# A change to a kernel

A Trainium2 kernel in Tile. Each change is traced through the code before it is run; then its result is given, and at the end why.

## The inputs

From the reference program:

~~~python
D_MODEL = 1024
BATCH = 1
SEQ = 256
DEPTH = 2
N_MIXERS = 2
N_CONV_LAYERS = (DEPTH + N_MIXERS - 1) // N_MIXERS
N_ATTN_LAYERS = DEPTH // N_MIXERS
CONV_WIDTH = 3
N_HEADS = 16
N_KV_HEADS = 4
HEAD_DIM = D_MODEL // N_HEADS
GROUP = N_HEADS // N_KV_HEADS
WINDOW = 128
BLOCK = 128
NEG_INF = -1e30
N_BUCKETS = 32
MAX_DISTANCE = 128
PEER_HEADS = 8
N_KEYS = 128
N_EXPERTS = N_KEYS * N_KEYS
PEER_TOPK = 16
QUERY_DIM = 256
SUB_DIM = QUERY_DIM // 2
PEER_CHUNK = 128
RMS_EPS = 1e-6
kernel_name = "hybrid_conv_swa_peer_encoder"
_drawn_inputs = setup_inputs
def setup_inputs(seed: int = 0) -> dict:
    key = jax.random.key(seed)
    ks = jax.random.split(key, 20)
    D = D_MODEL
    nrm = lambda k, shape, scale: jax.random.normal(k, shape, jnp.float32) * scale
    qkv_cols = (N_HEADS + 2 * N_KV_HEADS) * HEAD_DIM
    return {
        "x": nrm(ks[0], (BATCH, SEQ, D), 1.0),
        "conv_norm_g": 1.0 + nrm(ks[1], (N_CONV_LAYERS, D), 0.02),
        "conv_w_in": nrm(ks[2], (N_CONV_LAYERS, D, 3 * D), D ** -0.5),
        "conv_w": nrm(ks[3], (N_CONV_LAYERS, CONV_WIDTH, D), CONV_WIDTH ** -0.5),
        "conv_w_out": nrm(ks[4], (N_CONV_LAYERS, D, D), D ** -0.5),
        "attn_norm_g": 1.0 + nrm(ks[5], (N_ATTN_LAYERS, D), 0.02),
        "attn_w_qkv": nrm(ks[6], (N_ATTN_LAYERS, D, qkv_cols), D ** -0.5),
        "attn_sink": nrm(ks[7], (N_ATTN_LAYERS, N_HEADS), 0.5),
        "attn_w_o": nrm(ks[8], (N_ATTN_LAYERS, N_HEADS * HEAD_DIM, D), (N_HEADS * HEAD_DIM) ** -0.5),
        "rel_bias": nrm(ks[9], (N_BUCKETS, N_HEADS), 0.1),
        "ffn_norm_g": 1.0 + nrm(ks[10], (DEPTH, D), 0.02),
        "peer_w_q": nrm(ks[11], (DEPTH, D, PEER_HEADS * QUERY_DIM), D ** -0.5),
        "peer_subkeys": nrm(ks[12], (DEPTH, PEER_HEADS, 2, N_KEYS, SUB_DIM), SUB_DIM ** -0.5),
        "peer_u": nrm(ks[13], (DEPTH, N_EXPERTS, D), D ** -0.5),
        "peer_v": nrm(ks[14], (DEPTH, N_EXPERTS, D), D ** -0.5),
        "final_norm_g": 1.0 + nrm(ks[15], (D,), 0.02),
    }
def setup_inputs(seed=0):
    import zlib
    import numpy as np
    out = dict(_drawn_inputs(seed))
    spreads = {}
    factors = {'attn_norm_g': 8.0,
     'attn_sink': 8.0,
     'rel_bias': 7.997,
     'ffn_norm_g': 8.0,
     'peer_w_q': 3.693,
     'peer_subkeys': 3.701,
     'peer_u': 4.061,
     'peer_v': 3.651,
     'final_norm_g': 2.877}
    for name, (base, spread) in spreads.items():
        noise = np.random.default_rng([zlib.crc32(name.encode()), seed]).standard_normal(out[name].shape)
        drawn = base * np.exp(spread * noise) if base else spread * noise
        out[name] = __import__('jax').numpy.asarray(drawn.astype(out[name].dtype))
    for name, factor in factors.items():
        out[name] = (out[name] * factor).astype(out[name].dtype)
    return out
~~~

## The kernel

This version passes the check below. Parts that the changes do not touch are left out, as marked.

~~~python
from collections import deque
from contextlib import ExitStack
import concourse.bass as bass
import concourse.tile as tile
from concourse import mybir
from concourse._compat import with_exitstack
F32 = mybir.dt.float32
F32R = mybir.dt.float32r
BF16 = mybir.dt.bfloat16
I32 = mybir.dt.int32
U32 = mybir.dt.uint32
AF = mybir.ActivationFunctionType
ALU = mybir.AluOpType
AX = mybir.AxisListType
P = 128
T = 256
D = 1024
NT = T // P
KC = D // P
HEADS = 16
HD = 64
TOPK = 16
PH = 8
NSUB = 2 * PH
HALF = 64
EPS = 1e-6
LOW = -3.4e38
NEG = -1e30
SET, SETS, MAIN, LINE = 32, 4, 160, 16
FAR = (36, 64, 84)
FIRST, SPREAD, WARM = 20.0, 2.6, (6, 2, 2, 2, 4, 2)
class Background:
    def __init__(self, tc):
        self.tc = tc
        self.steps = deque()
        self.behind = None
        self.left = self.credit = 0.0
        self.calls = 1
    def plan(self, cost, calls):
        self.left, self.calls, self.credit = cost, calls, 0.0
    def cost(self):
        return sum(step[0] for step in self.steps)
    def add(self, cost, f, *a):
        self.steps.append((cost, f, a))
    def pump(self):
        self.credit += self.left / max(self.calls, 1)
        self.calls -= 1
        while self.steps and (self.credit > 0 or self.steps[0][0] == 0):
            self.step()
        self.credit = min(self.credit, 0.0)
    def step(self):
        cost, f, a = self.steps.popleft()
        self.credit -= cost
        self.left -= cost
        with self.tc.issue_after(self.behind):
            f(*a)
    def drain(self):
        while self.steps:
            self.step()
# ... lines 60 to 80 left out
):
    nc = tc.nc
    V, S, G, PE = nc.vector, nc.scalar, nc.gpsimd, nc.tensor
    const = ctx.enter_context(tc.tile_pool(name="const", bufs=1))
    big = ctx.enter_context(tc.tile_pool(name="big", bufs=1))
    strm = ctx.enter_context(tc.tile_pool(name="strm", bufs=2))
    ps = ctx.enter_context(tc.tile_pool(name="ps", bufs=2, space=bass.MemoryType.PSUM))
    dram = ctx.enter_context(tc.tile_pool(name="dram", bufs=1, space=bass.MemoryType.DRAM))
# ... lines 89 to 91 left out
    def matmul(*a, **k):
        newest[:] = [PE.matmul(*a, **k).ins]
        return newest[0]
    def transpose(*a):
        newest[:] = [PE.transpose(*a).ins]
        return newest[0]
    def in_turn():
        return tc.issue_after(newest[0])
    four = []
    def four_banks(pairs):
        if not four or four[1] != pairs:
            ctx_four.close()
            pool = tc.tile_pool(name="pairs" if pairs else "single", bufs=1, space=bass.MemoryType.PSUM)
            four[:] = [ctx_four.enter_context(pool), pairs]
        return four[0]
    def bank(tag, name):
        if tag == "acc":
            return four_banks(False).tile([P, 512], F32, tag=tag, name=name, bufs=4)
        return ps.tile([P, 512], F32, tag=tag, name=name, bufs=2)
    def two_banks(name):
        return four_banks(True).tile([P, 2, 512], F32, tag="pair", name=name, bufs=2)
    xs = const.tile([P, NT, D], F32, name="xs")
# ... lines 114 to 116 left out
    gain = const.tile([P, 4, KC], F32, name="gain")
    nc.scalar.dma_start(gain, gains)
    ident = const.tile([P, P], F32, name="ident")
    iota2 = const.tile([P, P, 2], BF16, name="iota2")
    iota16 = const.tile([P, TOPK, 2], BF16, name="iota16")
    G.iota(ident, pattern=[[1, P]], base=0, channel_multiplier=-1, allow_small_or_imprecise_dtypes=True)
    with tc.issue_after(V.tensor_scalar(ident, ident, 0.0, None, op0=ALU.is_equal).ins):
        V.tensor_scalar(gain, gain, -1.0 / 256.0, None, op0=ALU.mult)
    G.iota(iota16, pattern=[[1, TOPK], [0, 2]], base=0, channel_multiplier=0, allow_small_or_imprecise_dtypes=True)
    G.iota(iota2, pattern=[[1, P], [0, 2]], base=0, channel_multiplier=0, allow_small_or_imprecise_dtypes=True)
    token = const.tile([P, 1], F32, name="token")
    G.iota(token, pattern=[[0, 1]], base=0, channel_multiplier=1, allow_small_or_imprecise_dtypes=True)
    place_in_set = const.tile([P, 1], F32, name="place_in_set")
    for i in range(P // SET):
        G.iota(place_in_set[SET * i : SET * i + SET], pattern=[[0, 1]], base=0, channel_multiplier=1,
               allow_small_or_imprecise_dtypes=True)
    i1T = const.tile([P, P], BF16, name="i1T")
    i2T = const.tile([P, P], BF16, name="i2T")
    gT = const.tile([P, 3, P], BF16, name="gT")
    stat = const.tile([P, 16], F32, name="stat")
    yb = const.tile([P, T], F32, name="yb")
    far = yb[:, : SETS * 2 * SET].rearrange("p (s k) -> p s k", s=SETS)
    eps = const.tile([P, 1], F32, name="eps")
    V.memset(eps, EPS * D)
    blank = const.tile([P, P], F32, name="blank")
    V.memset(blank, 0.0)
    zeros = blank.bitcast(BF16)
    S.activation(stat[:, 10:11], eps, AF.Square)
    roomy = []
    def split_tile(src, spare=False, pieces=1):
        raw = strm.tile([P, D], F32, tag="raw", name="raw", bufs=4)
        hi = strm.tile([P, D], F32R, tag="hi", name="hi", bufs=3)
        if roomy:
            roomy[0] = not roomy[0]
            spare = roomy[0]
        lo = strm.tile([P, D], F32R, tag="oh2" if spare else "lo", name="lo", bufs=2)
        n = D // pieces
        for c in (slice(n * i, n * i + n) for i in range(pieces)):
            nc.sync.dma_start(raw[:, c], src[:, c])
            bg.rounded = (G.tensor_copy if pieces > 1 else S.copy)(hi[:, c], raw[:, c]).ins
            bg.behind = V.tensor_tensor(lo[:, c], raw[:, c], hi[:, c].bitcast(F32), ALU.subtract).ins
        return hi, lo
    def keep_warm(n):
        b = bank("u", "pwarm")
        for _ in range(n):
            matmul(
                b.rearrange("p (a c) -> p a c", a=2), zeros[:, :P], zeros[:, None, :].to_broadcast([P, 2, 256]),
                start=True, stop=True,
            )
    keep_warm(WARM[0])
    order = [w_in[i] for i in range(3 * KC)] + [w_out[i] for i in range(KC)]
    for layer in range(2):
        if layer == 1:
            order += [w_qk[KC], w_qk[KC + 1], w_qk[0], w_v[0], w_v[1]] + [w_qk[c] for c in range(1, 6)]
            order += [w_o[0], w_qk[6], w_o[1], w_qk[7]] + [w_o[c] for c in range(2, KC)]
        order += [w_q[layer, i] for i in range(NSUB)]
        order += [u[layer, i] for i in range(P)] + [v[layer, i] for i in range(P)]
    order = deque(order)
    ahead = deque()
    evicted = []
    def take(n=2):
        prefetch(n)
        return ahead.popleft()
    def prefetch(n, spare=False, pieces=1):
        while order and len(ahead) < n:
            with ExitStack() as held:
                for ins in evicted:
                    held.enter_context(tc.issue_after(ins))
                ahead.append(split_tile(order.popleft(), spare, pieces))
    def cols_product(dst, w, act, nth=None):
        hi, lo = (a.rearrange("p (k c) -> p k c", k=KC) for a in w)
        if nth == 0:
            turns = [(w, k, n) for w, n in ((hi, 0), (lo, 0), (hi, 1)) for k in range(KC)]
        elif nth == 1:
            turns = [(w, k, n) for w, n in ((hi, 0), (hi, 1), (lo, 0)) for k in range(KC)]
        else:
            turns = [(lo, k, 0) for k in range(KC)] + [(hi, k, n) for k in range(KC) for n in range(2)]
        for i, (w, k, n) in enumerate(turns):
            matmul(dst, w[:, k], act[:, k, T * n : T * n + T], start=(i == 0), stop=(i == 3 * KC - 1))
    def opened(dst, w, act):
        hi, lo = (a.rearrange("p (k c) -> p k c", k=KC) for a in w)
        def run(turns, start=False, stop=False):
            for i, (w, k, n) in enumerate(turns):
                with in_turn():
                    matmul(
                        dst, w[:, k], act[:, k, T * n : T * n + T],
                        start=start and i == 0, stop=stop and i == len(turns) - 1,
                    )
        run([(w, k, 0) for k in range(4) for w in (hi, lo)], start=True)
        yield
        run([(hi, k, 1) for k in range(4)])
        run([(w, k, 0) for k in range(4, KC) for w in (hi, lo)])
        run([(hi, k, 1) for k in range(4, KC)], stop=True)
    chain = []
    def after_chain():
        return tc.issue_after(chain[0]) if chain else ExitStack()
    def narrow(dst, act, nth=1):
        with after_chain():
            cols_product(dst, take(), act, nth)
        chain[:] = newest
    def wide_pair(b, act, between=None):
        pair = [[a.rearrange("p (k c) -> p k c", k=KC) for a in take(2 - i)] for i in range(2)]
        def part(i, low):
            for k in range(KC):
                with after_chain():
                    chain[:] = [
                        matmul(b[:, i, :T], pair[i][1][:, k], act[:, k, :T], start=False, stop=(k == KC - 1))
                        if low else matmul(b[:, i], pair[i][0][:, k], act[:, k], start=(k == 0), stop=False)
                    ]
        part(0, False)
        if between:
            with in_turn():
                between()
        if roomy:
            prefetch(1)
            bg.pump()
        part(1, False)
        if roomy:
            prefetch(2)
        else:
            bg.pump()
        part(0, True)
        prefetch(1)
        part(1, True)
        prefetch(2)
        bg.pump()
    def sum_of_parts(dst, b):
        S.copy(dst, b[:, :, T:])
        V.tensor_tensor(dst, b[:, :, :T], dst, ALU.add)
    def rows_product(acc, w, ah, al, first, between=None):
        hi, lo = w
        cols = [slice(512 * h, 512 * h + 512) for h in range(2)]
        for t in range(NT):
            for h in range(2):
                matmul(acc[t][h], ah[:, P * t : P * t + P], lo[:, cols[h]], start=first, stop=False)
        if between:
            between()
        for t in range(NT):
            for h in range(2):
                matmul(acc[t][h], ah[:, P * t : P * t + P], hi[:, cols[h]], start=False, stop=False)
                matmul(acc[t][h], al[:, P * t : P * t + P], hi[:, cols[h]], start=False, stop=False)
    def last_rows(acc, pairs):
        def one(t, h, c=slice(0, 512), to=None, between=None):
            for n, ((hi, lo), ah, al) in enumerate(pairs):
                for a, b in ((ah, lo), (ah, hi), (al, hi)):
                    if between and n and b is lo:
                        between()
                    ins = matmul(
                        acc[t][h][:, c] if to is None else to, a[:, P * t : P * t + P],
                        b[:, 512 * h + c.start : 512 * h + c.stop],
                        start=to is not None and a is ah and b is pairs[0][0][1],
                        stop=a is al and hi is pairs[-1][0][0],
                    )
            return ins
        return acc, one
    def accumulators(name):
        return [[bank("acc", f"{name}{t}{h}") for h in range(2)] for t in range(NT)]
    def add_to_x(acc, t, h):
        c = slice(512 * h, 512 * h + 512)
        return V.tensor_tensor(xs[:, t, c], acc[t][h], xs[:, t, c], ALU.add).ins
    def room_for_squares():
        return strm.tile([P, 512], BF16, tag="gates", name="squares", bufs=2)
    def squares_of(squares, t, h):
        return S.activation(
            squares, xs[:, t, 512 * h : 512 * h + 512], AF.Square, accum_out=stat[:, 2 * t + h : 2 * t + h + 1]
        ).ins
    def scale(t0, n):
        ss = stat[:, 2 * t0 : 2 * t0 + 2 * n].rearrange("p (t h) -> p t h", h=2)
        m, a, y = (stat[:, i + t0 : i + t0 + n] for i in (4, 6, 8))
        V.scalar_tensor_tensor(m, ss[:, :, 0], eps, ss[:, :, 1], op0=ALU.add, op1=ALU.add)
        V.tensor_scalar(y.bitcast(I32), m.bitcast(I32), -0.5, float(0x5F3759DF), op0=ALU.mult, op1=ALU.add)
        for c in (3.0, 12.0, 768.0):
            if n == 1:
                V.scalar_tensor_tensor(a, y, m, y, op0=ALU.mult, op1=ALU.mult)
            else:
                V.tensor_tensor(a, y, y, ALU.mult)
                V.tensor_tensor(a, a, m, ALU.mult)
            V.scalar_tensor_tensor(y, a, -c, y, op0=ALU.add, op1=ALU.mult)
        return y
    def turned_x(n, xn, last=None, opens=None):
        parts = [(t, h) for t in range(NT) for h in range(2)]
        banks = []
        def turn(i):
            t, h = parts[i]
            banks.append(bank("acc" if t else "g", "ptr").rearrange("p (k c) -> p k c", k=4))
            for j in range(4):
                k = 4 * h + j
                turned = transpose(banks[i][:, j], xs[:, t, P * k : P * k + P], ident)
            for j in range(4):
                k = 4 * h + j
                evicted[:] = [
                    S.activation(xn[:, k, P * t : P * t + P], banks[i][:, j], AF.Copy, scale=gain[:, n, k : k + 1]).ins
                ]
            return turned
        def low(i, j0=0, j1=4):
            t, h = parts[i]
            for j in range(j0, j1):
                k = 4 * h + j
                ins = V.scalar_tensor_tensor(
                    xn[:, k, T + P * t : T + P * t + P], banks[i][:, j], gain[:, n, k : k + 1],
                    xn[:, k, P * t : P * t + P].bitcast(F32), op0=ALU.mult, op1=ALU.subtract,
                ).ins
            return ins
        def turn_by_halves(i):
            t, h = parts[i]
            if i == 0:
                banks.extend(bank("g", "ptr").rearrange("p (k c) -> p k c", k=2) for _ in range(2))
            if h:
                banks.append(bank("acc", "ptr").rearrange("p (k c) -> p k c", k=4))
            for j in range(4):
                k = 4 * h + j
                to = banks[-1][:, j] if h else banks[j // 2][:, j % 2, P * t : P * t + P]
                transpose(to, xs[:, t, P * k : P * k + P], ident)
        def parted(h, t, j):
            k = 4 * h + j
            if h:
                return k, slice(P * t, P * t + P), banks[2 + t][:, j]
            return k, slice(0, T), banks[j // 2][:, j % 2]
        def high_of(h, t=0):
            for j in range(4):
                k, c, b = parted(h, t, j)
                evicted[:] = [S.activation(xn[:, k, c], b, AF.Copy, scale=gain[:, n, k : k + 1]).ins]
        def low_of(h, t=0, j0=0, j1=4):
            for j in range(j0, j1):
                k, c, b = parted(h, t, j)
                V.scalar_tensor_tensor(
                    xn[:, k, T + c.start : T + c.stop], b, gain[:, n, k : k + 1], xn[:, k, c].bitcast(F32),
                    op0=ALU.mult, op1=ALU.subtract,
                )
        if last:
            acc, one = last
            parts = [(t, h) for h in range(2) for t in range(NT)]
            for i in range(2):
                one(*parts[i])
                add_to_x(acc, *parts[i])
            prefetch(1, True)
            turn_by_halves(0)
            one(*parts[2])
            added = add_to_x(acc, *parts[2])
            turn_by_halves(1)
            high_of(0)
            with tc.issue_after(added):
                low_of(0, 0, 0, 3)
            def third():
                with in_turn():
                    turn_by_halves(2)
                high_of(1, 0)
            one(*parts[3], between=third)
            added = add_to_x(acc, *parts[3])
            with tc.issue_after(added):
                low_of(0, 0, 3, 4)
                low_of(1, 0)
            product = opened(opens, ahead.popleft(), xn)
            next(product)
            with in_turn():
                turn_by_halves(3)
            high_of(1, 1)
            low_of(1, 1)
            for _ in product:
                pass
            prefetch(1)
            evicted[:] = [bg.rounded]
        else:
            for i in range(4):
                with tc.issue_after(turn(i)):
                    keep_warm(WARM[1 + i])
                if i < 2:
                    ins = low(i)
            with tc.issue_after(ins):
                prefetch(1, False, 2)
            with tc.issue_after(bg.behind):
                low(2)
                low(3)
            prefetch(2)
        with tc.issue_after(evicted[0] if last else bg.rounded):
            squares = room_for_squares()
            for part in parts:
                squares_of(squares, *part)
        scale(0, NT)
        return xn
    def factors():
        b = bank("g", "pyb")
        for t in range(NT):
            transpose(b[:, P * t : P * t + P], stat[:, 8 + t : 9 + t].to_broadcast([P, P]), ident)
        S.copy(yb, b[:, :T])
    def times_factor(dst, b, n):
        V.tensor_tensor(
            dst, b.rearrange("p (a t) -> p a t", a=n), yb[:, None, :].to_broadcast([P, n, T]), ALU.mult
        )
    class Scratch:
        def __init__(self, tag, name, kb=64):
            self.t = big.tile([P, kb * 256], F32, tag=tag, name=name)
            self.at = 0
        def __call__(self, *shape, dtype=F32):
            n = 1
            for s in shape:
                n *= s
            a = self.t[:, self.at : self.at + n]
            self.at += n
            assert self.at <= self.t.shape[1], self.at
            if dtype != F32:
                a = a.bitcast(dtype)
            names = "abcd"[: len(shape)]
            if len(shape) > 1:
                a = a.rearrange(
                    f"p ({' '.join(names)}) -> p {' '.join(names)}", **dict(zip(names, shape))
                )
            return a
    def conv_mixer(sc):
        cw = sc(KC, 3)
        xn = turned_x(0, big.tile([P, KC, 2 * T], F32R, tag="xa", name="xn"))
        wait_for(nc.gpsimd.dma_start(cw, conv_w).ins, [bg.rounded])
        loaded = load_buckets(sc)
        z = big.tile([P, KC, 2 * T], F32R, tag="HB", name="z")
        ring = [(sc(2, T), sc(T + 2), sc(T)) for _ in range(2)]
        for _, ch, _ in ring:
            V.memset(ch, 0.0)
        def mixed(j, b0, b1):
            cs, ch, y = ring[j % 2]
            if 0 < j < KC - 1:
                sum_of_parts(cs, b0)
                V.tensor_tensor(cs, cs, yb[:, None, :].to_broadcast([P, 2, T]), ALU.mult)
            else:
                times_factor(cs, b0, 2)
            V.tensor_tensor(ch[:, 1 : T + 1], cs[:, 0], cs[:, 1], ALU.mult)
            V.tensor_scalar(y, ch[:, 0:T], cw[:, j, 0:1], None, op0=ALU.mult)
            V.scalar_tensor_tensor(y, ch[:, 1 : T + 1], cw[:, j, 1:2], y, op0=ALU.mult, op1=ALU.add)
            V.scalar_tensor_tensor(y, ch[:, 2 : T + 2], cw[:, j, 2:3], y, op0=ALU.mult, op1=ALU.add)
            V.tensor_tensor(y, y, yb, ALU.mult)
            V.tensor_tensor(y, b1[:, :T], y, ALU.mult)
            S.copy(z[:, j, :T], y)
            V.tensor_tensor(z[:, j, T:], y, z[:, j, :T].bitcast(F32), ALU.subtract)
        for j in range(KC):
            roomy[:] = [True] if 0 < j < KC - 1 else []
            if j == 2:
                bias_rows(*loaded)
                blank_table()
            if j in (2, 4, 6):
                blank_part(nc.gpsimd, bg.behind)
            wide = 0 < j < KC - 1
            b0, b1 = two_banks("pconv") if wide else bank("u", "pconv"), None
            if wide:
                wide_pair(b0, xn, (lambda: (factors(), mixed(*left))) if j == 1 else None)
            else:
                for i in range(2):
                    narrow(b0[:, T * i : T * i + T], xn, 3 * j + i)
            b1 = bank("g", "pgate")
            narrow(b1[:, :T], xn)
            if j == 0:
                left = j, b0, b1
            else:
                mixed(j, b0, b1)
        acc = accumulators("pout")
        for k in range(KC - 2):
            rows_product(acc, take(), z[:, k, :T], z[:, k, T:], k == 0)
            if k in (0, 3):
                blank_part(nc.gpsimd, bg.behind)
        return last_rows(acc, [(take(KC - k), z[:, k, :T], z[:, k, T:]) for k in (KC - 2, KC - 1)])
    table = dram.tile([P, P * P], F32, name="table")
    cells = table.rearrange("p (f o) -> (p f) o", o=1)
    far_tables = [dram.tile([P, P * 2 * SET], F32, name=f"far_table{i}") for i in range(1, SETS)]
    far_cells = [t.rearrange("p (f o) -> (p f) o", o=1) for t in far_tables]
    set_table = dram.tile([P, P * SET], F32, name="set_table")
    set_cells = set_table.rearrange("p (f o) -> (p f) o", o=1)
    ROWS = 2048
    blanked, blanks, group, far_group = [], deque(), ([], [], []), [([], []) for _ in far_tables]
    def wait_for(ins, others):
        for o in others:
            tc.add_manual_dep(
                ins, o.name, mybir.DependencyInfo(mybir.DependencyClass.Sync, mybir.DependencyReason.DATA),
                reason="transfers of one table in turn",
            )
    def blank_table():
        blanked[:] = [bg.behind]
        blanks.extend(table[:, ROWS * i : ROWS * i + ROWS] for i in range(P * P // ROWS))
    def blank_small_tables():
        blanks.extend(set_table[:, ROWS * i : ROWS * i + ROWS] for i in range(P * SET // ROWS))
        for t, at in zip(far_tables, FAR):
            n = 2 * SET * (at - at % 16)
            while n < P * 2 * SET:
                m = ROWS * 3 // 2 if P * 2 * SET - n == ROWS * 3 // 2 else ROWS
                blanks.append(t[:, n : n + m])
                n += m
    def blank_part(queue, *behind):
        dst = blanks.popleft().rearrange("p (a c) -> p a c", c=P)
        ins = queue.dma_start(dst, blank[:, None, :].to_broadcast([P, dst.shape[1], P])).ins
        wait_for(ins, [*blanked, *behind])
        blanked[:] = [ins]
    def additions(group, columns, to, places, gates, earlier, beside=()):
        new = [] if earlier else group[:]
        for k, c in enumerate(columns):
            def one():
                new.append(
                    nc.gpsimd.indirect_dma_start(
                        to, bass.IndirectOffsetOnAxis(ap=places[:, c : c + 1], axis=0), gates[:, c : c + 1], None,
                        compute_op=ALU.add,
                    ).ins
                )
            if earlier and k < 2:
                one()
                wait_for(new[k], earlier)
            else:
                with tc.issue_after(new[0]):
                    one()
            for g in [*beside, *new[:-1]]:
                tc.declare_no_dep(new[-1], g, reason="other cells")
        group[:] = new
    def far_additions(h, i, k0=0, k1=4, behind=()):
        own, other = far_group[i][h % 2], far_group[i][1 - h % 2]
        additions(
            own, range(4 * h + k0, 4 * h + k1), far_cells[i], far[:, 1 + i, :SET].bitcast(U32), far[:, 1 + i, SET:],
            () if k0 else (own[:] if h > 1 else blanked[:]), other,
        )
        for ins in own[k0:]:
            wait_for(ins, behind)
    def set_additions(h):
        additions(
            group[2], range(4 * h, 4 * h + 4), set_cells, far[:, 0, :SET].bitcast(U32), far[:, 0, SET:],
            group[2][:] if h else blanked[:],
        )
    bias_dram = dram.tile([HEADS, 511], F32, name="bias_dram")
    def load_buckets(sc):
        oh = sc(511)[:33]
        rb, row = sc(HEADS)[:33], sc(511)[:HEADS]
        V.memset(rb[32:33], NEG)
        for to, t in ((rb[0:32], relb), (oh, buckets)):
            wait_for(nc.gpsimd.dma_start(to, t).ins, [bg.rounded])
        return oh, rb, row
    def bias_rows(oh, rb, row):
        b = bank("g", "pbias")
        matmul(b[:HEADS, :511], rb, oh, start=True, stop=True)
        V.tensor_scalar(row, b[:HEADS, 510::-1], -1.0, None, op0=ALU.mult)
        nc.gpsimd.dma_start(bias_dram, row)
# ... lines 550 to 562 left out
    def attention(sc, last):
# ... lines 564 to 566 left out
        both = big.tile([P, 2, KC, 2 * T], F32R, tag="HB", name="xo")
        bk = bank("u", "pk")
        xn, o = turned_x(2, both[:, 0], last, bk[:, :T]), both[:, 1]
        ring = [(sc(2, 2, T + 1), sc(2, 2, 2, P), sc(2, 2, 2)) for i in range(3)]
        yq = sc(T)
        def all_values(i, bv):
            hi, lo = (a.rearrange("p (k c) -> p k c", k=4) for a in take())
            for t in range(NT):
                for k in range(4):
                    xh = xn[:, 4 * i + k, P * t : P * t + P]
                    xl = xn[:, 4 * i + k, T + P * t : T + P * t + P]
                    matmul(bv[t][:, :T], xh, lo[:, k], start=(i == 0 and k == 0), stop=False)
                    matmul(bv[t][:, :T], xh, hi[:, k], start=False, stop=False)
                    matmul(bv[t][:, :T], xl, hi[:, k], start=False, stop=(i == 1 and k == 3))
        def queries(c):
            b = bank("acc" if 4 <= c < 6 else "g", "pq")
            cols_product(b[:, :T], take(), xn)
            V.tensor_tensor(qk[:, c], b[:, :T], yq, ALU.mult)
        def scores(c):
            p, _, s = ring[c % 3]
            kc = KC + c // 4
            V.tensor_copy(p[:, :, :, T], sk[:, 2 * c : 2 * c + 2, None].to_broadcast([P, 2, NT]))
            b = [bank("u", "psc").rearrange("p (t k) -> p t k", t=2) for i in range(2)]
            for t in range(NT):
                for i in range(2):
                    r = slice(HD * i, HD * i + HD)
                    matmul(b[i][:, t], qk[r, c, P * t : P * t + P], qk[r, kc], start=True, stop=True)
            for t in range(NT):
                for i in range(2):
                    j0 = 383 - P * (1 - t)
                    h = 2 * c + i
                    V.tensor_tensor_reduce(
                        p[:, i, t, :T], b[i][:, t], bias[:, h, j0 : (j0 - T if j0 >= T else None) : -1],
                        1.0, sk[:, h : h + 1], ALU.add, ALU.min, s[:, 0, i, t : t + 1],
                    )
        def softened(c):
# ... lines 603 to 614 left out
        def turned(c):
            p, pt, _ = ring[c % 3]
            for i in range(2):
                bt = bank("u" if c >= KC - 3 else "g", "ppt").rearrange("p (t k q) -> p t k q", t=2, k=2)
                for t in range(NT):
                    for kt in range(NT):
                        transpose(bt[:, t, kt], p[:, i, t, P * kt : P * kt + P], ident)
                copied[:] = [S.copy(pt[:, i], bt).ins]
        def values(c):
            _, pt, _ = ring[c % 3]
            po = bank("g", "po")
            for t in range(NT):
                for kt in range(NT):
# ... lines 628 to 638 left out
        acc, copied = [], []
        def project(c, between=None):
            if c == 0:
                acc[:] = accumulators("pwo")
            rows_product(acc, take(), o[:, c, :T], o[:, c, T:], c == 0, between)
        def do(f, c, *a):
            with in_turn():
                f(c, *a)
        cols_product(bk[:, T:], take(), xn, 1)
        b0 = bank("u", "pq")
        with in_turn():
            cols_product(b0[:, :T], take(), xn)
        pair = [bank("acc", f"pv{t}") for t in range(NT)]
        all_values(0, pair)
        with in_turn():
            factors()
        with tc.issue_after(evicted[0]):
            copied[:] = [S.activation(stat[:, 10:11], eps, AF.Exp).ins]
        V.tensor_scalar(yq, yb, -1.0 / 8.0, None, op0=ALU.mult)
# ... lines 658 to 685 left out
    def peer(layer, last, meanwhile):
        sc = Scratch("HB", f"route{layer}")
        sk = sc(NSUB, P)
        with tc.issue_after(blanked[-1]):
            loaded = nc.gpsimd.dma_start(sk, subk[layer]).ins
        bq = bank("u", "pq")
        xr = turned_x(1 + 2 * layer, big.tile([P, KC, 2 * T], F32R, tag="HA", name=f"xr{layer}"), last, bq[:, :T])
        xn = big.tile([P, KC, 2 * T], F32R, tag="xa", name="xn")
# ... lines 694 to 696 left out
        sc.at = 32 * T
        scores.append(sc(NSUB, P))
        sv, si = sc(NT, NSUB, TOPK), sc(NT, NSUB, TOPK, dtype=U32)
        sib = sc(NSUB * TOPK).bitcast(BF16).rearrange("p (n k d) -> p n k d", n=NSUB, d=2)
# ... lines 701 to 713 left out
        def normed(k):
            w = whole[(k // 2) % 2]
            c = slice(k, k + 2)
            V.tensor_tensor(w, xr[:, c, :T].bitcast(F32), xr[:, c, T:].bitcast(F32), ALU.add)
            V.tensor_tensor(w, w, yb[:, None, :].to_broadcast([P, 2, T]), ALU.mult)
            S.copy(xn[:, c, :T], w)
            V.tensor_tensor(xn[:, c, T:], w, xn[:, c, :T].bitcast(F32), ALU.subtract)
        def best16(vals, idx, src, spare):
            V.max(vals[:, 0:8], src)
            V.max_index(idx[:, 0:8], vals[:, 0:8], src)
            V.match_replace(spare, vals[:, 0:8], src, LOW)
            V.max(vals[:, 8:16], spare)
            V.max_index(idx[:, 8:16], vals[:, 8:16], spare)
        def side(t, c):
            turn[0] += 1
            best16(sv[:, t, c], si[:, t, c], scores[t][:, c], rest[turn[0] % 4])
        def candidates(t, h0, h1):
            n = h1 - h0
            s = sv[:, t, 2 * h0 : 2 * h1].rearrange("p (h s) k -> p h s k", s=2)
            a, b = s[:, :, 0], s[:, :, 1]
            to = cand[:, h0:h1]
            V.tensor_tensor(
                to[:, :, 0:2].rearrange("p h r c -> p h (r c)"), b, a[:, :, 0:1].to_broadcast([P, n, TOPK]), ALU.add
            )
            V.tensor_tensor(
                to[:, :, 2:9],
                a[:, :, 1:8, None].to_broadcast([P, n, 7, 8]),
                b[:, :, None, 0:8].to_broadcast([P, n, 7, 8]),
                ALU.add,
            )
            V.tensor_tensor(to[:, :, 9], a[:, :, 8:16], b[:, :, 0:1].to_broadcast([P, n, 8]), ALU.add)
        def pick(t, h):
            best16(tv[:, h], tp[:, h], cand[:, h].rearrange("p r c -> p (r c)"), crest[h % 2])
        def decode(t, h0, h1):
            c = slice(TOPK * h0, TOPK * h1)
            flat = tp[:, h0:h1].rearrange("p h k -> p (h k)")
            r, o, rf, of, by = (a[:, c] for a in (line, col, linef, colf, beyond))
# ... lines 751 to 760 left out
        def lookup(t, s, h0, h1):
            n, c = TOPK * (h1 - h0), slice(TOPK * h0, TOPK * h1)
            if s == 0:
                V.tensor_copy(
# ... lines 765 to 776 left out
        def total(t, s, h0, h1):
            c = slice(TOPK * h0, TOPK * h1)
            for n in (8, 4, 2):
                V.tensor_tensor(pick16[:, 0:n, c], pick16[:, 0:n, c], pick16[:, n : 2 * n, c], ALU.add)
            V.tensor_tensor(sel[:, s, c], pick16[:, 0, c], pick16[:, 1, c], ALU.add)
        def gates(t, h0, h1):
# ... lines 783 to 791 left out
            else:
                for to, at, rows, k in crossed(gate, raw_gate, h0, h1):
                    V.tensor_tensor(to, at, small[rows, 1, h0:h1, None].to_broadcast([at.shape[0], n, k]), ALU.mult)
        def crossed(to, at, h0, h1):
            to, at = (a.rearrange("p (h k) -> p h k", h=PH)[:, h0:h1] for a in (to, at))
            low, high, first, last = slice(0, HALF), slice(HALF, P), slice(0, TOPK // 2), slice(TOPK // 2, TOPK)
            yield to, at, slice(0, P), TOPK
            yield to[high, :, first], at[low, :, last], low, TOPK // 2
            yield to[low, :, last], at[high, :, first], high, TOPK // 2
        def sent(h0, h1):
            c = slice(TOPK * h0, TOPK * h1)
            V.scalar_tensor_tensor(linef[:, c], sel[:, 0, c], float(P), sel[:, 1, c], op0=ALU.mult, op1=ALU.add)
            for to, at, rows, _ in crossed(place, linef, h0, h1):
                V.tensor_scalar(to, at, float(P), token[rows], op0=ALU.mult, op1=ALU.add)
            for h in range(h0, h1):
                for i in range(2):
                    if (h, i) < (6, 1):
                        tile_additions(h, i)
        def tile_additions(h, i, parts=(0, 1), behind=()):
            for part in parts:
                c0 = TOPK * h + TOPK // 4 * (2 * i + part)
                additions(
                    group[i], range(c0, c0 + TOPK // 4), cells, place, gate,
                    () if part else (group[i][:] if h else blanked[:]), group[1 - i],
                )
                for ins in group[i][-4:]:
                    wait_for(ins, behind)
        def in_lanes():
            behind = listed[:]
            for n in range(6):
                set_additions(n)
                tile_additions(*[(6, 1), (7, 0), (7, 1)][n // 2], parts=(n % 2,), behind=behind)
                behind = group[2][:]
        def with_far_sets():
            behind = group[2][:]
            set_additions(6)
            far_additions(0, 0, 0, 2, behind)
            behind = group[2][:]
            set_additions(7)
            far_additions(0, 0, 2, 4, behind)
            far_additions(1, 0, 0, 4, behind)
        listed = []
        def set_apart(i):
            n = SET * SETS
            def quarters(a):
                return a[:n].rearrange("p (h g k) -> p g h k", g=4, k=4)
            rows = slice(SET * i, SET * i + SET)
            if i == 0:
                V.scalar_tensor_tensor(linef[:n], sel[:n, 0], float(P), sel[:n, 1], op0=ALU.mult, op1=ALU.add)
# ... lines 841 to 844 left out
            for g in range(4):
                to = far[SET * g : SET * g + SET, i].rearrange("p (s h k) -> p s h k", s=2, k=4)
                V.tensor_scalar(
                    to[:, 0].bitcast(U32), quarters(linef)[rows, g], float(SET), place_in_set[rows],
                    op0=ALU.mult, op1=ALU.add,
                )
                listed[:] = [V.tensor_copy(to[:, 1], quarters(sel[:, 2])[rows, g]).ins]
        def turned():
            b = bank("g", "psel").rearrange("p (s q) -> p s q", s=4)
            for s in range(3):
                transpose(b[:, s], sel[:, s], ident)
            S.copy(i1T, b[:, 0])
            S.copy(i2T, b[:, 1])
            r = beyond
            V.tensor_copy(gT[:, 0], b[:, 2])
            V.tensor_tensor(r, b[:, 2], gT[:, 0], ALU.subtract)
            V.tensor_copy(gT[:, 1], r)
            V.tensor_tensor(gT[:, 2], r, gT[:, 1], ALU.subtract)
        def routed(t, h0, h1):
# ... lines 864 to 868 left out
            for s in range(2):
                for a in range(h0, h1, 4):
                    b = min(a + 4, h1)
                    bg.add(0.4 + 0.4 * (b - a), lookup, t, s, a, b)
                bg.add(0.5 + 0.9 * n, total, t, s, h0, h1)
# ... lines 874 to 884 left out
        def compared(c4):
            q = qT[(c4 // 4) % 2]
            for t in range(NT):
                b = bank("g", "psc4").rearrange("p (c n) -> p c n", c=4)
                for c in range(4):
                    matmul(b[:, c], q[:, c, P * t : P * t + P], sk[:, c4 + c], start=True, stop=True)
# ... lines 891 to 919 left out
        def first_picks():
            compared(NSUB - 4)
            for h0, h1 in ((2, 4), (4, PH)):
                for c in range(2 * h0, 2 * h1):
                    bg.add(1.4, side, 0, c)
                routed(0, h0, h1)
            bg.plan(bg.cost(), HALF // 2 - 4)
        def second_tile():
            for c in range(NSUB):
                bg.add(1.4, side, 1, c)
            routed(1, 0, PH)
        def lines(half, t0):
            n = (LINE, *FAR)[t0 // SET]
            return n - HALF if half else min(n, HALF)
        def one_hots(half, t0, made):
            oh1 = strm.tile([P, 4, P, 2], BF16, tag="oh1", name="oh1", bufs=2)
            oh2 = strm.tile([P, 4, 4, HALF, 2], BF16, tag="oh2", name="oh2", bufs=2)
            made[t0] = oh1, oh2
            def pairs(a, n):
                return a[:, t0 : t0 + 8].rearrange("p (a t) -> p a t", t=2)[:, :, None, :].to_broadcast([P, 4, n, 2])
            V.tensor_tensor(oh1, iota2[:, None].to_broadcast([P, 4, P, 2]), pairs(i1T, P), ALU.is_equal)
            n = lines(half, t0)
            keys = iota2[:, None, HALF * half : HALF * half + n]
            V.tensor_tensor(oh2[:, 0, :, :n], keys.to_broadcast([P, 4, n, 2]), pairs(i2T, n), ALU.is_equal)
            for j in range(3):
                V.tensor_tensor(oh2[:, 1 + j, :, :n], oh2[:, 0, :, :n], pairs(gT[:, j], n), ALU.mult)
        def spread(half, t0, made):
            hm, (oh1, oh2), n = halves[half], made.pop(t0), lines(half, t0)
            def times(b, c):
                V.tensor_tensor(hm[:, :n, c], b.rearrange("p t i -> p i t"), hm[:, :n, c], ALU.mult)
            if n == HALF:
                b = bank("g", "pg").rearrange("p (t i) -> p t i", t=8)
                for t in range(8):
                    for j in range(3):
# ... lines 954 to 956 left out
                        )
                return times(b, slice(P + t0, P + t0 + 8))
            m = 8 if 24 * n <= 512 else 4
            for t1 in range(0, 8, m):
                b = bank("g", "pg")[:, : 3 * m * n].rearrange("p (t j i) -> p t j i", t=m, j=3)
                for t in range(t1, t1 + m):
                    matmul(b[:, t - t1], oh1[:, t // 2, :, t % 2], oh2[:, 1:, t // 2, :n, t % 2], start=True, stop=True)
# ... lines 964 to 966 left out
                else:
                    g = strm.tile([P, m, n], F32, tag="gates", name="sums", bufs=2)
                V.tensor_reduce(g, b.rearrange("p t j i -> p t i j"), axis=AX.X, op=ALU.add)
                times(g, slice(P + t0 + t1, P + t0 + t1 + m))
        def spread_half(half):
            made = {}
# ... lines 973 to 986 left out
        halves = [
            big.tile([P, HALF, T], F32, tag="HA", name="hm0"),
# ... lines 989 to 991 left out
        def far_pump():
            if far_steps:
                h, i = far_steps.popleft()
                far_additions(h, i, behind=far_group[i - 1][h] if i and h < 2 else ())
        for half, hm in enumerate(halves):
# ... lines 997 to 999 left out
            for j in range(0, HALF, 2):
# ... lines 1001 to 1009 left out
                if half == 0 and j % 4 == 0 and blanks:
                    with tc.issue_after(bg.rounded):
                        blank_part(nc.scalar)
                b = two_banks("ph") if wide else bank("u", "ph")
                if wide:
                    wide_pair(b, xn)
# ... lines 1016 to 1033 left out
        acc = accumulators("pv")
        first, gates_of, sent_last, copied = [], {}, group[0] + group[1], []
        def load_gates(j):
            g = strm.tile([P, 2, MAIN], F32, tag="gates", name="gates", bufs=2)
            def load(t, c, n):
                return nc.scalar.dma_start(g[:, :, c : c + n], t[:, n * j : n * j + 2 * n].rearrange("p (a t) -> p a t", a=2)).ins
            if not first:
                with tc.issue_after(bg.rounded):
                    first.append(load(table, 0, P))
                wait_for(first[0], sent_last)
            else:
                with tc.issue_after(copied[0] if copied else first[0]):
                    load(table, 0, P)
            gates_of[j] = [(slice(0, P), g[:, :, :P])]
            if j >= LINE:
                with tc.issue_after(copied[0]):
                    ins = load(set_table, P, SET)
                if j == LINE:
                    wait_for(ins, group[2])
                gates_of[j] = [(slice(0, MAIN), g)]
            n = sum(j >= at for at in FAR)
            if n:
                f = strm.tile([P, n, 2, 2, SET], F32, tag="oh1" if n > 1 else "far_gates", name="far_gates", bufs=2)
                for i in range(n):
# ... lines 1058 to 1067 left out
                    if i == 2:
                        first[1:] = [ins]
                gates_of[j].append((slice(MAIN, MAIN + n * SET), f[:, :n]))
        def gated(j, behind):
            for c, g in gates_of.pop(j):
                h = halves[j // HALF][:, j % HALF : j % HALF + 2, c]
                with tc.issue_after(behind):
                    if c.start:
                        V.tensor_tensor(g[:, :, :, 0], g[:, :, :, 0], g[:, :, :, 1], ALU.add)
                        h, g = h.rearrange("p a (s t) -> p a s t", t=SET), g[:, :, :, 0].rearrange("p s a t -> p a s t")
                    ins = V.tensor_tensor(h, h, g, ALU.mult).ins
            return ins
        def split_pair(j):
            a = aring[:, (j // 2) % 4]
            src = halves[j // HALF][:, j % HALF : j % HALF + 2].rearrange("p a t -> p (a t)")
            copied[:] = [S.copy(a[:, 0], src).ins]
            return V.tensor_tensor(a[:, 1], src, a[:, 0].bitcast(F32), ALU.subtract).ins
# ... lines 1085 to 1087 left out
        ins = gated(0, ended)
        load_gates(4)
        ins = split_pair(0)
        gated(2, ins)
        load_gates(6)
        for j in range(0, P, 2):
# ... lines 1094 to 1105 left out
            a = aring[:, (j // 2) % 4]
            parts = [(a[:, 0, c], a[:, 1, c]) for c in (slice(0, T), slice(T, 2 * T))]
            for i, part in enumerate(parts):
                if j + i >= P - kept:
                    held.append((take(1 + (not held)), *part))
                    if kept == 3:
                        prefetch(P - 1 - j - i, True)
# ... lines 1113 to 1120 left out
    def prepare_attention(part):
        if part == 0:
            held.append(Scratch("HA", "mix1"))
        if part < PH:
            load_bias(held[0], part)
        elif part == PH:
            V.tensor_scalar(held[0].held[1], held[0].held[1], -1.0, None, op0=ALU.mult)
# ... lines 1128 to 1130 left out
    def last_row(part):
        if part == 8:
            row = held[0][0]
            with tc.issue_after(bg.behind):
                V.tensor_scalar(row, row, -16.0, None, op0=ALU.mult)
        if part == 0:
            sc = Scratch("HA", "last")
            held.append((sc(D), sc(NT, D)))
            nc.scalar.dma_start(
                held[0][0], bass.AP(tensor=last_gain.tensor, offset=last_gain.offset, ap=[[0, P], [1, D]])
            )
    acc, one = peer(1, last, last_row)
    row, y = held.pop()
    total, part, root = stat[:, 4:6], stat[:, 6:8], stat[:, 8:10]
    ends = [(t, c) for t in range(NT) for c in (slice(0, 512), slice(512, 768), slice(768, D))]
    ends[:2] = [(0, slice(0, 512)), (0, slice(512, D))]
    ends.pop(2)
    def weighed(t, c):
        return V.tensor_tensor(y[:, t, c], xs[:, t, c], row[:, c], ALU.mult).ins
    def stored(queue, t, c):
        queue.dma_start(out[P * t : P * t + P, c], y[:, t, c])
    def by_scalar_engine(t, c, queue):
        done = S.activation(y[:, t, c], y[:, t, c], AF.Copy, scale=root[:, t : t + 1]).ins
        stored(queue, t, c)
        return done
    def by_vector_engine(t, c, queue):
        V.scalar_tensor_tensor(y[:, t, c], xs[:, t, c], root[:, t : t + 1], row[:, c], op0=ALU.mult, op1=ALU.mult)
        stored(queue, t, c)
    def rooted(t, sums):
        m, r, a = total[:, t : t + 1], root[:, t : t + 1], stat[:, 14 + t : 15 + t]
        root_of[:] = [S.activation(a, sums[-1], AF.Sqrt, bias=part[:, t : t + 1]).ins]
        V.tensor_tensor(m, sums[-1], part[:, t : t + 1], ALU.add)
        V.reciprocal(r, a)
        V.scalar_tensor_tensor(a, r, m, r, op0=ALU.mult, op1=ALU.mult)
        return V.scalar_tensor_tensor(r, a, -3.0, r, op0=ALU.add, op1=ALU.mult).ins
# ... lines 1166 to 1169 left out
    for n, (t, c) in enumerate(ends):
        h = c.start // 512
        if c.start == 768:
            b = bank("u", "pend")[:, :T]
            one(t, h, slice(T, 512), b)
            added = V.tensor_tensor(xs[:, t, c], b, xs[:, t, c], ALU.add).ins
        else:
            one(t, h, slice(0, c.stop - c.start))
            added = add_to_x(acc, t, h)
        with tc.issue_after(added):
            sums[t].append(stat[:, (0, 1, 2, 3, 11)[n] : (0, 1, 2, 3, 11)[n] + 1])
            squared = S.activation(squares[:, : c.stop - c.start], xs[:, t, c], AF.Square, accum_out=sums[t][-1]).ins
            if t == 0:
# ... lines 1183 to 1186 left out
        if (t, c.stop) == (1, 512):
            with tc.issue_after(root_0):
                rooted(0, sums[0])
            with tc.issue_after(squared):
                by_scalar_engine(0, slice(0, 512), nc.sync)
        if (t, c.stop) == (1, 768):
            with tc.issue_after(added):
                weighed(1, slice(0, 512))
                V.scalar_tensor_tensor(part[:, 1:2], sums[1][0], eps, sums[1][1], op0=ALU.add, op1=ALU.add)
    with tc.issue_after(squared):
        rooted(1, sums[1])
        with tc.issue_after(root_of[0]):
            by_scalar_engine(0, slice(512, D), nc.sync)
        by_scalar_engine(1, slice(0, 512), nc.scalar)
        by_vector_engine(1, slice(512, D), nc.sync)
def _bucket_rows():
    import numpy as np
    steps = [1, 2, 3, 4, 5, 6, 7, 8, 12, 16, 23, 32, 46, 64, 91]
    rows = np.zeros((33, 511), np.float32)
    for r in range(-255, 256):
        b = sum(abs(r) >= s for s in steps) + (16 if r > 0 else 0)
        rows[b if abs(r) <= 128 else 32, r + 255] = 1.0
    return rows
# ... lines 1210 to 1212 left out
    def cols(w):
        n = w.shape[1] // P
        return w.reshape(KC, P, n, P).transpose(2, 1, 0, 3).reshape(n, P, D)
# ... lines 1216 to 1244 left out
def kernel(**inputs):
# ... lines 1246 to 1250 left out
    for name, a in _layout({k: _np.asarray(w) for k, w in inputs.items()}).items():
        arrays[f"in_{name}"] = a
        args.append(nc.dram_tensor(f"in_{name}", a.shape, mybir.dt.from_np(a.dtype), kind="ExternalInput").ap())
    out = nc.dram_tensor("out_0", (T, D), F32, kind="ExternalOutput").ap()
# ... lines 1255 to 1259 left out
~~~

## The check

Each version is built for the chip and then run in the instruction-level simulator with its race detector on. The run must end, and the outputs must be finite and agree with the reference within bounds. A version can fail by a data race, a semaphore race, a deadlock, NaN or inf, wrong values, a read of memory that it has not written, or a refusal by the build. The simulator fills memory that was never written with NaN and refuses most reads of bytes that still belong to an earlier tile. Tile gives a tile its slot at its first write; tiles of one tag take their slots in the order in which the code first writes them, while other ready work may be reordered; a deadlock over slots is found when the kernel is built.

## Change 1, to the kernel above

~~~diff
--- before.py
+++ after.py
@@ -332,17 +332,22 @@
             if h:
                 return k, slice(P * t, P * t + P), banks[2 + t][:, j]
             return k, slice(0, T), banks[j // 2][:, j % 2]
+        highs = {}
         def high_of(h, t=0):
             for j in range(4):
                 k, c, b = parted(h, t, j)
                 evicted[:] = [S.activation(xn[:, k, c], b, AF.Copy, scale=gain[:, n, k : k + 1]).ins]
+                highs[h, t, j] = evicted[0]
         def low_of(h, t=0, j0=0, j1=4):
             for j in range(j0, j1):
                 k, c, b = parted(h, t, j)
-                V.scalar_tensor_tensor(
+                ins = V.scalar_tensor_tensor(
                     xn[:, k, T + c.start : T + c.stop], b, gain[:, n, k : k + 1], xn[:, k, c].bitcast(F32),
                     op0=ALU.mult, op1=ALU.subtract,
-                )
+                ).ins
+                for i in range(4):
+                    if i != j:
+                        tc.declare_no_dep(ins, highs[h, t, i], reason="both read")
         if last:
             acc, one = last
             parts = [(t, h) for h in range(2) for t in range(NT)]
~~~

### Trace

1. The diff is one hunk inside `turned_x`.
- `highs = {}` and `highs[h, t, j] = evicted[0]` record each ScalarE activation of `high_of`. This is Python bookkeeping only.
- `low_of` keeps its `scalar_tensor_tensor` unchanged and names it `ins`.
- New: `tc.declare_no_dep(ins, highs[h, t, i])` for every `i != j`. It removes edges between a VectorE op and three ScalarE ops. It touches the PSUM tiles in `banks` (tags "g" and "acc") and `xn`. No shapes, tags or pools change.

2. Is this code reached? `high_of` and `low_of` run only under `if last:`. `attention` calls `turned_x(2, both[:, 0], last, ...)` and `peer` calls `turned_x(1 + 2 * layer, ..., last, ...)`. The first such call is `peer(0)` with the `last_rows` result of `conv_mixer`, so the path runs three times.

3. Are the keys present when read? The trace order is `high_of(0)`, then `low_of(0, 0, 0, 3)`. Then `third` runs `high_of(1, 0)` inside `one(*parts[3], between=third)`, followed by `low_of(0, 0, 3, 4)` and `low_of(1, 0)`. Last come `high_of(1, 1)` and `low_of(1, 1)`. In `one`, `between` fires when `n and b is lo`, which holds at n = 1 because there are at least two pairs. Every `highs[h, t, i]` is filled before its lookup, so no KeyError arises.

4. SBUF footprints in `xn`. High i writes `xn[:, k_i, c]` with k_i = 4h + i. Low j reads `xn[:, k_j, c]` and writes `xn[:, k_j, T + c]`. For i ≠ j the k differ, so the bytes are disjoint. The read-after-write on `xn[:, k_j, c]` keeps its edge because i = j is skipped. In SBUF the removed edges guarded nothing.

5. PSUM layout for h = 0. `banks[0]` and `banks[1]` are two "g" tiles of [128, 512] fp32, one 2 KiB bank each, viewed with k = 2. `parted(0, 0, j)` gives `banks[j // 2][:, j % 2]`:
- j = 0: bank A, columns 0–255.
- j = 1: bank A, columns 256–511.
- j = 2 and j = 3: the two halves of bank B.
All accesses cover 128 partitions, so all four quadrants.

6. Is ScalarE's read of bank A ordered against VectorE's? ScalarE issues high 0, 1, 2, 3. Low 0 reads A[0:256] and now waits only on high 0. High 1 reads A[256:512] right after high 0. Before the change, Tile's bank-level tracking made low 0 wait for high 1, since the pair is two engines on one bank within one tensor. `declare_no_dep(low0, high1)` removes exactly that edge.

7. Does another edge cover it? `with tc.issue_after(added)` ties low 0 to `add_to_x(acc, *parts[2])` on VectorE. That op waits on the matmuls of `one(0, 1)` and on `xs[:, 0, 512:1024]`. It has no relation to `high_of(0)`, which is traced after it. Low 0 also waits on the transposes of `turn_by_halves(0)` and `(1)`, and high 1 waits on those same transposes. No chain leads from high 1 to low 0, or from low 0 to high 1. The pair is unordered.

8. Is read against read a fault? The Trainium skill, "PSUM — Partial Sum Buffer", states that two engines on one bank and quadrant collide even when both read and even at disjoint columns. It reports that this raises the collision error and that the readers get wrong data. The reason "both read" therefore holds for SBUF but not for a PSUM bank.

9. The other trips of h = 0. The ScalarE queue is FIFO by the same page.
- Low 1 waits on high 1, the later reader of A, so it is covered.
- Low 2 reads B[0:256] and waits on high 2 only, while high 3 reads B[256:512]. This is the same exposure as low 0.
- Low 3 waits on high 3, the last ScalarE reader of B.

10. h = 1. `banks[2 + t]` is one "acc" bank viewed with k = 4, at 128 columns per j. All four highs read it. Low 0 waits only on high 0, so highs 1, 2 and 3 are unordered with it. In `low_of(1, 1)`, traced directly after `high_of(1, 1)` with no `issue_after`, low 0 becomes ready as high 0 finishes, which is when high 1 starts. Overlap there is the natural schedule, and lows 1 and 2 are exposed in the same way.

11. Remaining places. Tile releases still depend on all accessors, so slot reuse of "g" and "acc" is unaffected. Removing edges cannot create a cycle. Operands and engines are unchanged, and `declare_no_dep` is called in the same form as in `additions`, with the later instruction first. The values computed are the same when no collision occurs.

12. Weighing. The build should succeed and the dataflow is intact. The fault is an unordered ScalarE read and VectorE read of one PSUM bank. It is first met in `peer(0)`'s `turned_x`, with low 0 against high 1 on the "g" bank, and again on the "acc" banks in `low_of(1, 0)` and `low_of(1, 1)`. The missing edge is missing on every schedule. The forecast is a PSUM bank conflict reported by the race detector.

Verdict before the run: it fails with a data race (chance of passing: 8 in 100).

### Result

The version failed with a data race.

~~~text
PsumBankConflict: PSUM bank conflict (core 0): DVE READ(ptr_1104) and the earlier Activation READ(ptr_1104) both use PSUM bank 2, partitions 0-31, and nothing orders them: the earlier instruction is Activation instruction #71 and engine DVE is only synchronized with Activation instructions through #70.
Prior Instruction I-1122 : ACT Activation out=[dt.float32r@xr0_1083_set+512:[[4096, 128], [1, 256]]] in=[dt.float32@ptr_1104_set+256:[[512, 128], [1, 256]], 0, dt.float32@gain_74_set+9:[[32, 128], [1, 1]], 0] func=ActivationFunctionType.Copy  update:S[Activation_49]++1
Current Instruction I-1125 : DVE TensorScalarPtr wait:S[Activation_49]>=69 out=[dt.float32r@xr0_1083_set+256:[[4096, 128], [1, 256]]] in=[dt.float32@ptr_1104_set:[[512, 128], [1, 256]], dt.float32@gain_74_set+8:[[32, 128], [1, 1]], dt.float32@xr0_1083_set:[[4096, 128], [1, 256]]] op0=AluOpType.mult reverse0=False op1=AluOpType.subtract reverse1=False apply_transpose=False is_tensor_scalar_addr=False is_scalar_tensor_tensor=True is_tensor_tensor_scan=False negate_second_output=False  update:S[DVE_49]++1
~~~

## Why change 1 failed

Another version passed the same check. Against the failing version:

~~~diff
--- before.py
+++ after.py
@@ -322,32 +322,28 @@
             if i == 0:
                 banks.extend(bank("g", "ptr").rearrange("p (k c) -> p k c", k=2) for _ in range(2))
             if h:
-                banks.append(bank("acc", "ptr").rearrange("p (k c) -> p k c", k=4))
+                own = [bank("acc", "ptr").rearrange("p (k c) -> p k c", k=4) for _ in range(1 + 2 * t)]
+                banks.append([own[min(j, 2 * t)][:, j] for j in range(4)])
             for j in range(4):
                 k = 4 * h + j
-                to = banks[-1][:, j] if h else banks[j // 2][:, j % 2, P * t : P * t + P]
+                to = banks[-1][j] if h else banks[j // 2][:, j % 2, P * t : P * t + P]
                 transpose(to, xs[:, t, P * k : P * k + P], ident)
         def parted(h, t, j):
             k = 4 * h + j
             if h:
-                return k, slice(P * t, P * t + P), banks[2 + t][:, j]
+                return k, slice(P * t, P * t + P), banks[2 + t][j]
             return k, slice(0, T), banks[j // 2][:, j % 2]
-        highs = {}
         def high_of(h, t=0):
             for j in range(4):
                 k, c, b = parted(h, t, j)
                 evicted[:] = [S.activation(xn[:, k, c], b, AF.Copy, scale=gain[:, n, k : k + 1]).ins]
-                highs[h, t, j] = evicted[0]
         def low_of(h, t=0, j0=0, j1=4):
             for j in range(j0, j1):
                 k, c, b = parted(h, t, j)
-                ins = V.scalar_tensor_tensor(
+                V.scalar_tensor_tensor(
                     xn[:, k, T + c.start : T + c.stop], b, gain[:, n, k : k + 1], xn[:, k, c].bitcast(F32),
                     op0=ALU.mult, op1=ALU.subtract,
-                ).ins
-                for i in range(4):
-                    if i != j:
-                        tc.declare_no_dep(ins, highs[h, t, i], reason="both read")
+                )
         if last:
             acc, one = last
             parts = [(t, h) for h in range(2) for t in range(NT)]
~~~

The cause is `tc.declare_no_dep(ins, highs[h, t, i], reason="both read")`. For h = 0, `parted` returns `banks[j // 2][:, j % 2]`, so j = 0 and j = 1 share a bank. The message names this pair in `peer(0)`, where n = 1:
- I-1122 is `high_of` at j = 1: `ptr_1104` offset 256, `gain` offset 8 + 1 = 9, `xr0` offset 512.
- I-1125 is `low_of` at j = 0: `ptr_1104` offset 0, `gain` offset 8, output offset 256.

I-1125 keeps its edge to high 0, whose output it reads, and loses the edge to high 1. VectorE is synchronized through #70 while #71 reads bank 2.

The deciding rule is in the Trainium skill, "PSUM — Partial Sum Buffer": two engines on one bank and quadrant collide, even when both read disjoint columns. The message agrees. By that page, an overlap on a chip raises status 1004 and mostly returns wrong data.

In the original kernel, Tile's same-bank edges protected these reads. The repair deletes the `declare_no_dep` loop, which restores them and is a cure. Its `own[min(j, 2 * t)]` puts the t = 1 "acc" parts in three banks, so j = 0 and j = 1 share none. The second exposure, on "acc" (not run), is absent there: reads still sharing a bank keep their edges.

The trace in hindsight. Steps 6 to 8 decided it: low 0 lost its edge to high 1 on one "g" bank, `issue_after(added)` does not replace that edge, and read against read counts as a collision. The message confirms the pair and the place forecast in step 12, `xr0` in `peer(0)`. Read with the two passing versions, which lack the `declare_no_dep` loop, it also bears out step 6's claim that the removed edge was what ordered this pair. Step 2's `peer(0)` call and its count of three runs rested on left-out lines, and `xr0` settles only the first. Step 3's "at least two pairs" is printed only for `conv_mixer`. The exposures in steps 9 and 10 (low 2 against high 3, and the "acc" banks) are not run.

To carry over. When a change adds `declare_no_dep` between a ScalarE and a VectorE instruction, map each PSUM operand to its bank and quadrant. Two reads of disjoint columns that share both still need the edge, unless another wait orders them.
